# Two-layer decoder forward pass: latent attention, gated recurrence, convolutional FFN

A Trainium2 kernel in Tile, and a series of changes to it. Each change is traced through the code, then its result is given.

The kernel streams 6160 weight tiles of 128×128 from HBM on the sync queue, eight to a chunk, through four `raw` buffers. The scalar engine copies each chunk to a float32r high part, the vector engine subtracts it to get the low part, and `mm` issues three accumulating matmuls per tile into one PSUM tile. Every `mm` ends in `tick`, which counts down work queued with `later` and steps the background generators added with `add_bg`; norms, evacuations and the recurrence `hgrn` are woven between matmuls in this way. Semaphores are derived from the order in which the code traces reads and writes, so a reader traced before its writer is not made to wait for it. The tick counts therefore decide what each reader sees.

## The inputs

The reference program's inputs, by name, type and shape:

~~~text
x_prompt: float32 [1, 256, 2048]
x_sample: float32 [1, 64, 2048]
cache_mla_latent: float32 [1, 1, 512, 512]
cache_mla_krope: float32 [1, 1, 512, 64]
state_pool: float32 [1, 1, 15, 1024]
state_hgrn: float32 [1, 1, 16, 128, 128]
state_ffn_conv: float32 [2, 1, 2, 11264]
g_mix: float32 [2, 2048]
g_ffn: float32 [2, 2048]
g_final: float32 [2048]
w_in_a: float32 [1, 2048, 2112]
g_qa: float32 [1, 512]
w_qb: float32 [1, 512, 1536]
g_kva: float32 [1, 512]
w_uk: float32 [1, 512, 8, 128]
w_uv: float32 [1, 512, 8, 128]
w_pool: float32 [1, 4, 256, 256]
pool_scale: float32 [1, 1024]
w_out_a: float32 [1, 2048, 2048]
w_in_c: float32 [1, 2048, 8192]
lb_param: float32 [1, 2048]
g_onorm: float32 [1, 128]
w_out_c: float32 [1, 2048, 2048]
w_up: float32 [2, 2048, 11264]
conv_w: float32 [2, 3, 11264]
conv_b: float32 [2, 11264]
w_down: float32 [2, 5632, 2048]
~~~

## The kernel

This version passes the check below. Parts that the changes do not touch are left out, as marked.

~~~python
import numpy as np
import concourse.bacc as bacc
import concourse.bass as bass
import concourse.tile as tile
from concourse import mybir
from concourse.bass_utils import run_bass_kernel_spmd
F32 = mybir.dt.float32
F32R = mybir.dt.float32r
U8 = mybir.dt.uint8
AF = mybir.ActivationFunctionType
ALU = mybir.AluOpType
AX = mybir.AxisListType
P = 128
D = 2048
KD = D // P
LP, LS = 256, 64
T = LP + LS
PAST = 512
NKEY = T + PAST
DFF = 5632
MFF = DFF // P
QF = 11
NQ = MFF // QF
HEADS = 8
RD = 64
SCALE = (128 + RD) ** -0.5
CHEADS = 16
EPS = 1e-6
F_MIN = 1e-30
WINDOWS = (2, 4, 8, 16)
KEEP = 15
SUB = 8
CH = 8
RAW = 4
AHEAD = 3
NTILES = 6160
V_MIX, V_FFN, V_FIN, V_QA, V_KVA, V_PS, V_LB, V_ON, V_CNT, NV = 0, 32, 64, 80, 84, 88, 96, 112, 113, 129
LEVELS = (1, 2, 4, 8, 16, 32, 64)
class Trunk:
    def __init__(self, nc, tc, io):
        self.nc, self.tc, self.io = nc, tc, io
        self.order = []
        self.uid = 0
        self.pending = []
        self.bgs = []
        self.next_hi = self.next_lo = 0
    def name(self, s="t"):
        self.uid += 1
        return f"{s}{self.uid}"
    def psum(self):
        return self.ps.tile([P, 512], F32, tag="ps", name=self.name("ps"))
    def quad(self, dt=F32):
        return self.qp.tile([P, 4, T], dt, tag="q", name=self.name("q"))
    def tmp(self, tag, shape, dt=F32, bufs=2, pool=None):
        return (pool or self.tp).tile(shape, dt, tag=tag, bufs=bufs, name=self.name(tag))
    def load_chunk(self, c):
        if c * CH >= NTILES:
            return
        t = self.wp.tile([P, CH, P], F32, tag="raw", bufs=RAW, name=self.name("raw"))
        self.nc.sync.dma_start(t, self.io["w"][c].rearrange("p (t m) -> p t m", t=CH))
        self.raw[c] = t
    def warm(self, func):
        t = self.cp.tile([P, 1], F32, tag="warm", bufs=1, name=self.name("warm"))
        self.nc.scalar.activation(t, self.eps, func)
    def split_hi(self, s):
        per = CH // SUB
        c, o = s // per, (s % per) * SUB
        hi = self.wp.tile([P, SUB, P], F32R, tag="whi", bufs=AHEAD + 1, name=self.name("whi"))
        self.nc.scalar.copy(hi, self.raw[c][:, o:o + SUB])
        self.whl[s] = [hi, None]
    def split_lo(self, s):
        per = CH // SUB
        c, o = s // per, (s % per) * SUB
        lo = self.wp.tile([P, SUB, P], F32R, tag="wlo", bufs=AHEAD + 1, name=self.name("wlo"))
        self.nc.vector.tensor_tensor(lo, self.raw[c][:, o:o + SUB], self.whl[s][0].bitcast(F32), op=ALU.subtract)
        self.whl[s][1] = lo
        if o + SUB == CH:
            del self.raw[c]
            self.load_chunk(c + RAW)
    def split_ahead(self, hi, lo):
        last = NTILES // SUB - 1
        while self.next_hi <= min(hi, last):
            self.split_hi(self.next_hi)
            self.next_hi += 1
        while self.next_lo <= min(lo, last):
            self.split_lo(self.next_lo)
            self.next_lo += 1
    def next_w(self, key, k, m):
        n = len(self.order)
        self.order.append((key, k, m))
        s, i = divmod(n, SUB)
        if i == 0:
            self.whl.pop(s - 1, None)
            self.split_ahead(s + AHEAD, s + AHEAD - 1)
        if i == 5:
            self.split_ahead(-1, s + AHEAD)
        hi, lo = self.whl[s]
        self.wpos = hi, lo, i
        return hi[:, i], lo[:, i]
    def next_w2(self, key, k, m):
        self.next_w(key, k, m)
        self.next_w(key, k, m + 1)
        hi, lo, i = self.wpos
        assert i % 2 == 1
        return tuple(t[:, i - 1:i + 1].rearrange("p a m -> p (a m)") for t in (hi, lo))
    def later(self, tiles, fn):
        self.pending.append([tiles, fn])
    def flush(self):
        while self.pending:
            todo, self.pending = self.pending, []
            for _, fn in todo:
                fn()
    def tick(self):
        for e in self.pending:
            e[0] -= 1
        due = [e for e in self.pending if e[0] <= 0]
        if due:
            self.pending = [e for e in self.pending if e[0] > 0]
            for e in due:
                e[1]()
        for e in list(self.bgs):
            e[1] -= 1
            if e[1] <= 0:
                self.step_bg(e)
    def add_bg(self, gen, delay):
        self.bgs.append([gen, delay])
    def step_bg(self, e):
        try:
            e[1] = next(e[0])
        except StopIteration:
            self.bgs.remove(e)
    def drain_bg(self):
        while self.bgs:
            self.step_bg(self.bgs[0])
    def mm(self, acc, key, k, m, xs, first, last):
        wh, wl = self.next_w(key, k, m)
        xh, xl = xs
        t = self.nc.tensor
        t.matmul(acc, wh, xh, start=first, stop=False)
        t.matmul(acc, wh, xl, start=False, stop=False)
        t.matmul(acc, wl, xh, start=False, stop=last)
        self.tick()
    def gemm(self, key, ms, ks, xs, evac, first=1, rest=1, tail=0, on_k=None, before=None):
        groups = [ms[:first]]
        i = first
        while i < len(ms):
            groups.append(ms[i:i + rest])
            i += rest
        for gi, g in enumerate(groups):
            accs = [self.psum()[:, :T] for _ in g]
            if gi == 0 and tail:
                steps = [(j, k) for j in range(len(g)) for k in ks[:-tail]]
                steps += [(j, k) for j in range(len(g)) for k in ks[-tail:]]
            else:
                steps = [(j, k) for k in ks for j in range(len(g))]
            for j, k in steps:
                if gi == 0 and on_k is not None and j == 0:
                    on_k(k)
                self.mm(accs[j], key, k, g[j], xs(k), k == ks[0], k == ks[-1])
            if gi == 0 and before is not None:
                before()
            for j, m in enumerate(g):
                evac(m, accs[j])
    def split_scaled(self, hi, lo, src, g, wait=0):
        self.nc.scalar.activation(hi, src, AF.Copy, scale=g)
        self.soon(wait, lambda: self.nc.vector.scalar_tensor_tensor(
            lo, src, g, hi.bitcast(F32), op0=ALU.mult, op1=ALU.subtract))
    def split_plain(self, hi, lo, src, wait=0):
        self.nc.scalar.copy(hi, src)
        self.soon(wait, lambda: self.nc.vector.tensor_tensor(lo, src, hi.bitcast(F32), op=ALU.subtract))
    def soon(self, wait, fn):
        if wait:
            self.later(wait, fn)
        else:
            fn()
    def new_ssq(self):
        return self.cp.tile([P, T], F32, tag="ssq", bufs=2, name=self.name("ssq"))
    def add_sq(self, ssq, src, first, wait=0):
        nc = self.nc
        if first:
            nc.scalar.activation(ssq, src, AF.Square)
        else:
            sq = self.cp.tile([P, T], F32, tag="sq", bufs=2, name=self.name("sq"))
            nc.scalar.activation(sq, src, AF.Square)
            self.soon(wait, lambda: nc.vector.tensor_add(ssq, ssq, sq))
    def std(self, ssq, n):
        p = self.psum()[:, :T]
        self.nc.tensor.matmul(p, self.ones, ssq, start=True, stop=True)
        std = self.cp.tile([P, T], F32, tag="std", bufs=1, name=self.name("std"))
        self.nc.scalar.activation(std, p, AF.Sqrt, bias=self.eps, scale=1.0 / n)
        return std
    def rstd(self, std, tag="rstd", bufs=2):
        r = self.cp.tile([P, T], F32, tag=tag, bufs=bufs, name=self.name(tag))
        self.nc.vector.reciprocal(r, std)
        return r
    def vec(self, i):
        return self.vecs[:, i:i + 1]
    def xt(self, k):
        return self.x[k // 4][:, k % 4]
    def begin_norm(self, gbase):
        self.xh = [self.quad(F32R) for _ in range(4)]
        self.xl = [self.quad(F32R) for _ in range(4)]
        self.ssq = self.new_ssq()
        self.gbase = gbase
    def prep(self, k, wait=2):
        src = self.xt(k)
        self.split_scaled(self.xh[k // 4][:, k % 4], self.xl[k // 4][:, k % 4], src, self.vec(self.gbase + k), wait)
        self.add_sq(self.ssq, src, k == 0, wait)
    def end_norm(self):
        std = self.std(self.ssq, D)
        def end():
            self.r = self.rstd(std)
        self.later(3, end)
    def spread(self, held, evac, start, step):
        for i, (m, acc) in enumerate(held):
            self.later(start + step * i, lambda m=m, acc=acc: evac(m, acc))
    def xs(self, k):
        return self.xh[k // 4][:, k % 4], self.xl[k // 4][:, k % 4]
    def add_x(self, m, acc):
        self.nc.vector.tensor_add(self.xt(m), acc, self.xt(m))
    def run(self):
        nc, tc, io = self.nc, self.tc, self.io
        with (
            tc.tile_pool(name="cp", bufs=1) as self.cp,
            tc.tile_pool(name="wp", bufs=1) as self.wp,
            tc.tile_pool(name="qp", bufs=20) as self.qp,
            tc.tile_pool(name="ps", bufs=8, space=bass.MemoryType.PSUM) as self.ps,
        ):
            cp = self.cp
            self.eps = cp.tile([P, 1], F32, name="eps")
            nc.gpsimd.memset(self.eps, EPS)
            self.warm(AF.Sqrt)
            self.vecs = cp.tile([P, NV], F32, name="vecs")
            self.x = [self.quad() for _ in range(4)]
            self.raw, self.whl = {}, {}
            nc.gpsimd.dma_start(self.vecs, io["vecs"])
            self.first = []
            for i in range(2):
                t = self.wp.tile([P, CH, P], F32, tag="raw", bufs=RAW, name=self.name("raw"))
                src = io["w"][0].rearrange("p (t m) -> p t m", t=CH)
                nc.sync.dma_start(t[:, :CH // 2], src[:, i * CH // 2:(i + 1) * CH // 2])
                self.first.append(t)
                nc.sync.dma_start(self.x[0][:, i], io["x"][0, :, i])
            for k in range(2, 4):
                nc.sync.dma_start(self.x[0][:, k], io["x"][0, :, k])
            self.load_chunk(1)
            nc.sync.dma_start(self.x[1], io["x"][1])
            self.load_chunk(2)
            self.mats = cp.tile([P, 3, P], F32, name="mats")
            self.ones, self.ident, self.perm = (self.mats[:, i] for i in range(3))
            self.layer0()
            self.ffn(0, V_MIX + KD)
            self.layer1()
            self.ffn(1, None)
            self.final()
        assert len(self.order) == NTILES, len(self.order)
    def layer0(self):
        nc, tc, io = self.nc, self.tc, self.io
        with tc.tile_pool(name="l0", bufs=1) as self.tp:
            tp = self.tp
            self.latT = tp.tile([P, 4, NKEY], F32, name="latT")
            self.kpe = tp.tile([P, NKEY], F32, name="kpe")
            self.latn = tp.tile([P, 7, 512], F32, name="latn")
            self.rope = tp.tile([P, 2, T], F32, name="rope")
            self.misc = (
                (self.latT[:, :, T:], io["latT"]),
                (self.kpe[:, T:], io["kpe"]),
                (self.latn[LS:, 2], io["latn"][LS:, 0]), (self.latn[:, 3:], io["latn"][:, 1:]),
            )
            with tc.tile_pool(name="l0a", bufs=1) as self.sp:
                ys = self.project()
                self.flush()
            with tc.tile_pool(name="l0b", bufs=1) as self.sp:
                self.attention(ys)
    def project(self):
        nc, io = self.nc, self.io
        poolst = self.sp.tile([P, 8, KEEP], F32, name="poolst")
        poolout = self.sp.tile([P, 8, 2, KEEP], F32, name="poolout")
        def load_misc():
            for dst, src in (*self.misc, (poolst, io["poolst"])):
                nc.sync.dma_start(dst, src)
        self.later(50, load_misc)
        self.begin_norm(V_MIX)
        hi = self.wp.tile([P, SUB, P], F32R, tag="whi", bufs=AHEAD + 1, name="whi_first")
        lo = self.wp.tile([P, SUB, P], F32R, tag="wlo", bufs=AHEAD + 1, name="wlo_first")
        self.whl[0] = [hi, lo]
        self.next_hi = self.next_lo = 1
        for k in range(2):
            c = slice(k * SUB // 2, (k + 1) * SUB // 2)
            raw = self.first[k][:, :SUB // 2]
            nc.scalar.copy(hi[:, c], raw)
            self.prep(k, 0)
            nc.vector.tensor_tensor(lo[:, c], raw, hi[:, c].bitcast(F32), op=ALU.subtract)
            self.load_chunk(RAW - 1 + k)
            nc.sync.dma_start(self.x[2 + k], io["x"][2 + k])
        nc.sync.dma_start(self.mats, io["mats"])
        nc.sync.dma_start(self.rope, io["rope"])
        self.split_ahead(1, 1)
        self.prep(2, 0)
        def on_k(k):
            if k + 3 < KD:
                self.prep(k + 3)
        ckv = self.quad()
        st = {}
        def evac_kv(m, acc):
            if m == 0:
                st["ssq"] = self.new_ssq()
            nc.vector.tensor_tensor(ckv[:, m], acc, self.r, op=ALU.mult)
            self.add_sq(st["ssq"], ckv[:, m], m == 0, 2)
        pre = []
        self.gemm("kv", list(range(4)), list(range(KD)), self.xs, lambda m, acc: pre.append((m, acc)), first=4,
                  on_k=on_k)
        self.later(2, self.end_norm)
        self.spread(pre, evac_kv, 9, 4)
        def evac_rope(m, acc):
            kr = self.tmp("kr", [P, T], bufs=1)
            nc.vector.tensor_tensor(kr, acc, self.r, op=ALU.mult)
            self.later(4, lambda: self.rotate(kr, [(self.kpe[:, :T], slice(0, P))]))
            self.later(8, lambda: nc.gpsimd.dma_start(io["o_kpe"], self.kpe[:RD, :T]))
        self.gemm("rope", [0], list(range(KD)), self.xs, evac_rope)
        def lat_std():
            st["std"] = self.std(st["ssq"], 512)
        def lat_norm():
            rkv = self.rstd(st["std"], tag="rkv", bufs=1)
            for m in range(4):
                nc.vector.scalar_tensor_tensor(
                    self.latT[:, m, :T], ckv[:, m], self.vec(V_KVA + m), rkv, op0=ALU.mult, op1=ALU.mult)
            nc.gpsimd.dma_start(io["o_lat"], self.latT[:, :, :T])
            self.lath, self.latl = self.quad(F32R), self.quad(F32R)
            nc.scalar.copy(self.lath[:, :, :LP], self.latT[:, :, :LP])
            self.later(4, lambda: nc.vector.tensor_tensor(
                self.latl[:, :, :LP], self.latT[:, :, :LP], self.lath[:, :, :LP].bitcast(F32), op=ALU.subtract))
        def lat_tr(i, n):
            p = self.psum()
            for m in range(4):
                nc.tensor.transpose(p[:, m * P:(m + 1) * P], self.latT[:, m, i * P:(i + 1) * P], self.ident)
            nc.scalar.copy(self.latn[:n, i], p[:n])
        self.later(16, lat_std)
        self.later(20, lat_norm)
        for i, n in enumerate((P, P, LS)):
            self.later(40 + 4 * i, lambda i=i, n=n: lat_tr(i, n))
        cq = self.quad()
        sq = {}
        def evac_q(m, acc):
            if m == 0:
                sq["ssq"] = self.new_ssq()
                sq["h"], sq["l"] = self.quad(F32R), self.quad(F32R)
            nc.vector.tensor_tensor(cq[:, m], acc, self.r, op=ALU.mult)
            self.add_sq(sq["ssq"], cq[:, m], m == 0, 2)
            self.split_scaled(sq["h"][:, m], sq["l"][:, m], cq[:, m], self.vec(V_QA + m), 2)
        self.gemm("q", list(range(4)), list(range(KD)), self.xs, evac_q)
        def q_std():
            sq["std"] = self.std(sq["ssq"], 512)
        def q_norm():
            self.rq = self.rstd(sq["std"], tag="rq", bufs=1)
# ... lines 356 to 360 left out
        NE = KEEP + LP + KEEP + LS
# ... lines 362 to 389 left out
        def evac_p(m, acc):
            self.split_scaled(yh[m // 4][:, m % 4], yl[m // 4][:, m % 4], acc, self.vec(V_PS + m))
# ... lines 392 to 395 left out
        def ys(k):
            k -= 8
            return yh[k // 4][:, k % 4], yl[k // 4][:, k % 4]
# ... lines 399 to 413 left out
    def attention(self, yp):
        nc, tc, io = self.nc, self.tc, self.io
        def pool_half(a, b, **kw):
            self.gemm("wo_a", list(range(a, b)), list(range(8, 16)), yp, self.add_x, **kw)
# ... lines 418 to 427 left out
        pt = self.sp.tile([P, 11, P], F32, name="pt")
# ... lines 429 to 433 left out
            def evac_n(m, acc):
                q = self.tmp("qn", [P, T], pool=self.sp)
                nc.vector.tensor_tensor(q, acc, self.rq, op=ALU.mult)
                self.split_plain(qt[:, 0, m % 2], qt[:, 1, m % 2], q)
            def evac_r(m, acc):
                kr = self.tmp("kr", [P, T], bufs=1)
                nc.vector.tensor_tensor(kr, acc, self.rq, op=ALU.mult)
                b = bd[j % 2]
                self.later(5, lambda: self.rotate(
                    kr, [(b[0:64, :, 0:64], slice(0, 64)), (b[64:128, :, 64:128], slice(64, 128))]))
# ... lines 444 to 450 left out
                def evac_l(m, acc, hh=hh):
                    dst = ql[m // 2][:, m % 2, :, hh]
                    src = acc.rearrange("p (c q) -> p c q", q=64)
                    if m % 2:
                        nc.scalar.copy(dst, src)
                    else:
                        nc.vector.tensor_copy(dst, src)
# ... lines 458 to 463 left out
            def norm(u, v, o, n):
                if u == 4:
                    nc.vector.tensor_add(v[:, 4:5], v[:, 4:5], v[:, 5:6])
                nc.vector.reciprocal(v[:, 6:7], v[:, 4:5])
                nc.vector.tensor_scalar_mul(pq[:, o:o + n], pq[:, o:o + n], v[:, 6:7])
# ... lines 469 to 508 left out
        def part_e():
            oq = self.quad(F32R).rearrange("p a t -> p (a t)")[:, :1024].rearrange("p (s c) -> p s c", s=2)
            p = self.psum()
            for r in range(4):
                for kt in range(5):
                    nc.tensor.matmul(p[:, r * P:(r + 1) * P], self.latn[:, 2 + kt, r * P:(r + 1) * P],
                                     pt[:, kt if kt < 4 else 10], start=kt == 0, stop=kt == 4)
            self.split_plain(oq[:, 0], oq[:, 1], p)
            return oq.rearrange("p s (r c) -> p s r c", r=4)
# ... lines 518 to 520 left out
            def three(acc, xh, xl, w, r):
                nc.tensor.matmul(acc, xh, w[0], start=r == 0, stop=False)
                nc.tensor.matmul(acc, xl, w[0], start=False, stop=False)
                nc.tensor.matmul(acc, xh, w[1], start=False, stop=r == 3)
# ... lines 525 to 575 left out
        self.begin_norm(V_FFN)
        def evac(m, acc):
            self.add_x(m, acc)
            self.prep(m)
# ... lines 580 to 591 left out
    def ffn(self, l, next_g):
        nc, tc, io = self.nc, self.tc, self.io
        with tc.tile_pool(name=f"ffn{l}", bufs=1) as self.tp:
            cw = self.tp.tile([P, 2 * MFF, 6], F32, name=self.name("cw"))
            nc.gpsimd.dma_start(cw, io["conv"][l])
            cs = self.tp.tile([P, 2 * MFF, 2, 2], F32, name=self.name("cs"))
            NE = 4 + T
            held = {}
            def conv(m, acc):
                hx = self.tmp("hx", [P, NE], bufs=4)
                nc.gpsimd.memset(hx[:, 0:2], 0.0)
                nc.gpsimd.tensor_copy(hx[:, 2 + LP:4 + LP], cw[:, m, 4:6])
                nc.vector.tensor_tensor(hx[:, 2:2 + LP], acc[:, :LP], self.r[:, :LP], op=ALU.mult)
                nc.vector.tensor_tensor(hx[:, 4 + LP:], acc[:, LP:], self.r[:, LP:], op=ALU.mult)
                nc.gpsimd.tensor_copy(cs[:, m, 0], hx[:, LP:LP + 2])
                nc.gpsimd.tensor_copy(cs[:, m, 1], hx[:, NE - 2:])
                c = self.tmp("c", [P, NE - 2], bufs=4)
                nc.scalar.activation(c, hx[:, 2:], AF.Identity, bias=cw[:, m, 3:4], scale=cw[:, m, 2:3])
                return hx, c
            def taps(m, hx, c):
                nc.vector.scalar_tensor_tensor(c, hx[:, 1:NE - 1], cw[:, m, 1:2], c, op0=ALU.mult, op1=ALU.add)
                nc.vector.scalar_tensor_tensor(c, hx[:, :NE - 2], cw[:, m, 0:1], c, op0=ALU.mult, op1=ALU.add)
            def evac_up(m, acc):
                hx, c = conv(m, acc)
                def rest_a():
                    taps(m, hx, c)
                    s = self.tmp("sa", [P, NE - 2])
                    nc.scalar.activation(s, c, AF.Silu)
                    held[m] = s
                def rest_b(uh=uh, ul=ul):
                    taps(m, hx, c)
                    s = held.pop(m - MFF)
                    u = self.tmp("u", [P, T])
                    nc.vector.tensor_tensor(u[:, :LP], s[:, :LP], c[:, :LP], op=ALU.mult)
                    nc.vector.tensor_tensor(u[:, LP:], s[:, LP + 2:], c[:, LP + 2:], op=ALU.mult)
                    i = (m - MFF) % QF
                    self.split_plain(uh[i // 4][:, i % 4], ul[i // 4][:, i % 4], u, 2)
                self.later(3, rest_a if m < MFF else rest_b)
            for q in range(NQ):
                uh = [self.quad(F32R) for _ in range(3)]
                ul = [self.quad(F32R) for _ in range(3)]
                ms = [m for j in range(QF) for m in (q * QF + j, MFF + q * QF + j)]
                if q == 0:
                    pre = []
                    def hold(m, acc):
                        pre.append((m, acc))
                    self.later(26, self.end_norm)
                    self.gemm(f"up{l}", ms[:4], list(range(KD)), self.xs, hold, first=4)
                    self.spread(pre, evac_up, 1, 6)
                    self.gemm(f"up{l}", ms[4:], list(range(KD)), self.xs, evac_up)
                else:
                    self.gemm(f"up{l}", ms, list(range(KD)), self.xs, evac_up)
                last = q == NQ - 1
                if last:
                    nc.gpsimd.dma_start(io["o_conv"][l], cs)
                    if next_g is not None:
                        self.begin_norm(next_g)
                    else:
                        self.ssq = self.new_ssq()
                        self.later(40, lambda: self.warm(AF.Sqrt))
                def evac_down(m, acc):
                    self.add_x(m, acc)
                    if last:
                        if next_g is not None:
                            self.prep(m)
                        else:
                            self.add_sq(self.ssq, self.xt(m), m == 0)
                us = lambda k, q=q: (uh[(k - q * QF) // 4][:, (k - q * QF) % 4],
                                     ul[(k - q * QF) // 4][:, (k - q * QF) % 4])
                self.gemm(f"down{l}", list(range(KD)), list(range(q * QF, (q + 1) * QF)), us, evac_down,
                          first=2, tail=1)
            self.flush()
    def layer1(self):
        nc, tc, io = self.nc, self.tc, self.io
        with tc.tile_pool(name="l1", bufs=1) as self.tp:
            tp = self.tp
            self.masks = tp.tile([P, 8, P], U8, name="masks")
            t = self.tmp("hs", [P, 8, P], bufs=1)
            nc.gpsimd.dma_start(t, io["masks"])
            nc.gpsimd.tensor_copy(self.masks, t)
            self.qz = tp.tile([P, 2, P], F32, name="qz")
            nc.gpsimd.memset(self.qz, 0.0)
            self.vz = tp.tile([P, 2, P], F32, name="vz")
            nc.gpsimd.memset(self.vz, 0.0)
            lbs = tp.tile([P, 4, CHEADS], F32, name="lbs")
            lb, oml = lbs[:, 0], lbs[:, 1]
            e, rs = lbs[:, 2], lbs[:, 3]
            src = self.vecs[:, V_LB:V_LB + CHEADS]
            nc.vector.tensor_sub(e, src, src)
            nc.scalar.activation(e, e, AF.Exp)
            nc.vector.reciprocal(rs, e)
            nc.vector.tensor_mul(rs, e, rs)
            nc.vector.tensor_sub(lb, rs, rs)
# ... lines 685 to 687 left out
            self.ol = [self.quad(F32R) for _ in range(4)]
            cur = {}
            def evac(i, acc):
                pr, kind, hh = i // 8, i % 8 // 2, i % 2
                d = cur[pr]
                n = ("hf", "hq", "hv", "hg")[kind]
                if not hh:
                    d[n] = self.tmp(n, [P, 2 * T], bufs=2 if kind < 2 else 1)
                t = d[n]
                if not hh:
                    nc.vector.tensor_tensor(t[:, :T], acc, self.r, op=ALU.mult)
                    return
                nc.vector.tensor_tensor(t[:, T + LS:], acc[:, :LP], self.r[:, :LP], op=ALU.mult)
                nc.vector.tensor_tensor(t[:, T:T + LS], acc[:, LP:], self.r[:, LP:], op=ALU.mult)
                if kind == 2:
                    return
                s = self.tmp("hs", [P, 2 * T], bufs=1)
                nc.scalar.activation(s, t, AF.Sigmoid)
                def rest_f():
                    k = d["hk"] = self.tmp("hk", [P, 2 * T], bufs=2)
                    for j in range(2):
                        h, c = 2 * pr + j, slice(j * T, (j + 1) * T)
                        nc.vector.tensor_scalar(s[:, c], s[:, c], oml[:, h:h + 1], lb[:, h:h + 1],
                                                op0=ALU.mult, op1=ALU.add)
                    nc.vector.tensor_scalar_max(t, s, F_MIN)
                    nc.vector.tensor_scalar(k, s, -1.0, 1.0, op0=ALU.mult, op1=ALU.add)
                def rest_qg():
                    nc.vector.tensor_tensor(t, t, s, op=ALU.mult)
                self.later(5, rest_qg if kind else rest_f)
            ks = list(range(KD))
            for pr in range(CHEADS // 2):
                cur[pr] = {}
                ms = [8 * pr + i for i in range(8)]
                if pr == 0:
                    pre = []
                    self.later(26, self.end_norm)
                    self.gemm("in_c", ms[:4], ks, self.xs, lambda m, acc: pre.append((m, acc)), first=4)
                    self.spread(pre, evac, 1, 6)
                else:
                    self.gemm("in_c", ms[:4], ks, self.xs, evac)
                self.add_bg(self.hgrn(pr, cur[pr]), 34 if pr == 0 else 11)
                self.gemm("in_c", ms[4:], ks, self.xs, evac)
            ys = lambda k: (self.oh[k // 4][:, k % 4], self.ol[k // 4][:, k % 4])
            self.gemm("wo_c", list(range(KD)), list(range(8)), ys, self.add_x)
            self.drain_bg()
            self.begin_norm(V_FFN + KD)
            def evac2(m, acc):
                self.add_x(m, acc)
                self.prep(m)
            self.gemm("wo_c", list(range(KD)), list(range(8, 16)), ys, evac2)
            self.flush()
    def hgrn(self, pr, d):
        nc, io = self.nc, self.io
        NW = 5
        q, k, f = d["hq"], d["hk"], d["hf"]
        s0 = self.tmp("s0", [P, 2, P], bufs=1)
        nc.gpsimd.dma_start(s0, io["s0"][2 * pr:2 * pr + 2].rearrange("h d v -> d h v"))
        at = self.tmp("at", [P, NW, P], bufs=1)
        nc.gpsimd.memset(at, 0.0)
        def win(t, w):
            return t[:, w * P:(w + 1) * P]
        def five(fn):
            a, b = self.psum(), self.psum()
            for w in range(NW):
                fn(a[:, w * P:(w + 1) * P] if w < 4 else b[:, :P], w)
            return a.rearrange("p (w c) -> p w c", c=P), b[:, :P].rearrange("p (w c) -> p w c", c=P)
        def level(skip=None):
            def one(o, w):
                if w != skip:
                    nc.tensor.matmul(o, win(k, w), win(q, w), start=True, stop=True)
            return five(one)
        def place(i, p, skip=None):
            spans = ((0, 4, 0), (4, 5, 1)) if skip is None else ((0, 2, 0), (3, 4, 0), (4, 5, 1))
            for a, b, j in spans:
                src = p[j][:, a:b] if j == 0 else p[j]
                nc.vector.copy_predicated(at[:, a:b], self.masks[:, i:i + 1].to_broadcast([P, b - a, P]), src)
        def turn(src, name):
            dst = self.tmp(name, [P, NW, P], bufs=1)
            a, b = five(lambda o, w: nc.tensor.transpose(o, win(src, w), self.ident))
            nc.scalar.copy(dst[:, :4], a)
            nc.scalar.copy(dst[:, 4:], b)
            return dst
        p = level()
        yield 2
        nc.vector.tensor_tensor(q, q, f, op=ALU.mult)
        place(0, p)
        yield 4
        tot = f
        for i, hb in enumerate(LEVELS):
            p = level(2 if hb == 64 else None)
            yield 2
            nb = 2 * T // (2 * hb)
            qv, kv = (t.rearrange("p (b two h) -> p b two h", two=2, h=hb) for t in (q, k))
            tv = tot.rearrange("p (b two) -> p b two", two=2)
            for a, b in ((0, 2), (3, 5)) if hb == 64 else ((0, nb),):
                qs, kl = qv[:, a:b, 1], kv[:, a:b, 0]
                nc.vector.tensor_tensor(qs, qs, tv[:, a:b, 0:1].to_broadcast([P, b - a, hb]), op=ALU.mult)
                nc.vector.tensor_tensor(kl, kl, tv[:, a:b, 1:2].to_broadcast([P, b - a, hb]), op=ALU.mult)
            nt = self.tmp(f"tot{hb}", [P, nb], bufs=1)
            nc.vector.tensor_tensor(nt, tv[:, :, 0], tv[:, :, 1], op=ALU.mult)
            place(i + 1, p, 2 if hb == 64 else None)
            if hb == 32:
                ts = nt
            tot = nt
            yield 4
        kt = turn(k, "kt")
        nc.gpsimd.tensor_copy(self.qz[:, 0, :LS], q[:, LP:T])
        nc.gpsimd.tensor_copy(self.qz[:, 1, LS:], q[:, T:T + LS])
        yield 2
        vt = turn(d["hv"], "vt")
        yield 2
        nc.gpsimd.tensor_copy(self.vz[:LS, 0], vt[:LS, 2])
        nc.gpsimd.tensor_copy(self.vz[LS:, 1], vt[LS:, 2])
        yield 4
        sa, sb = self.psum(), self.psum()
        for j in range(2):
            for i in range(2):
                w = 3 * j + i
                nc.tensor.matmul(sa[:, (2 * i + j) * P:(2 * i + j + 1) * P], kt[:, w], vt[:, w], start=True, stop=True)
        nc.tensor.matmul(sb[:, :2 * P], kt[:, 2], self.vz.rearrange("p j v -> p (j v)"), start=True, stop=True)
        s1 = self.tmp("s1", [P, 2, P], bufs=1)
        so = self.tmp("so", [P, 2, 2, P], bufs=1)
        nc.scalar.copy(s1, sa[:, :2 * P].rearrange("p (j v) -> p j v", v=P))
        yield 2
        for j in range(2):
            nc.vector.scalar_tensor_tensor(so[:, j, 0], s1[:, j], tot[:, 3 * j + 1:3 * j + 2],
                                           sa[:, (2 + j) * P:(3 + j) * P], op0=ALU.mult, op1=ALU.add)
            nc.vector.scalar_tensor_tensor(so[:, j, 1], s0[:, j], ts[:, 4 + j:5 + j],
                                           sb[:, j * P:(j + 1) * P], op0=ALU.mult, op1=ALU.add)
        nc.gpsimd.dma_start(io["o_hgrn"][2 * pr:2 * pr + 2].rearrange("h d a v -> d h a v"), so)
        yield 3
        def out(o, w):
            nc.tensor.matmul(o, at[:, w], vt[:, w], start=True, stop=w in (0, 3))
            if w in (1, 4):
                nc.tensor.matmul(o, win(q, w), s1[:, w // 3], start=False, stop=True)
            if w == 2:
                for j in range(2):
                    nc.tensor.matmul(o, self.qz[:, j], s0[:, j], start=False, stop=j == 1)
# ... lines 826 to 851 left out
        for hi, lo, src in parts:
            nc.vector.tensor_tensor(lo, src, hi.bitcast(F32), op=ALU.subtract)
    def final(self):
        nc, io = self.nc, self.io
        r = self.rstd(self.std(self.ssq, D))
        for k in range(KD):
# ... lines 858 to 860 left out
            if k == 0:
                nc.sync.dma_start(io["o_y"][0, :, 0], self.x[0][:, 0])
            elif k % 2 == 0:
                eng = nc.scalar if k % 4 == 0 else nc.sync
                for c in ((k - 1, k),) if j else ((k - 1,), (k,)):
                    ii, jj = divmod(c[0], 4)
                    eng.dma_start(io["o_y"][ii, :, jj:jj + len(c)], self.x[ii][:, jj:jj + len(c)])
            elif k == KD - 1:
                nc.sync.dma_start(io["o_y"][i, :, j], self.x[i][:, j])
def constants():
    mats = np.zeros((P, 3, P), np.float32)
    mats[:, 0] = 1.0
    mats[:, 1] = np.eye(P, dtype=np.float32)
    for o in range(P):
        mats[o // 64 * 64 + (o % 64 + 32) % 64, 2, o] = 1.0
    inv = (10000.0 ** (-np.arange(0, RD, 2) / RD)).astype(np.float32)
    pos = np.concatenate([np.arange(LP), PAST + np.arange(LS)]).astype(np.float32)
    ang = (pos[:, None] * inv[None, :]).astype(np.float64)
    c, s = np.cos(ang).astype(np.float32).T, np.sin(ang).astype(np.float32).T
    rope = np.stack([np.concatenate([c, c, c, c]), np.concatenate([-s, s, -s, s])], axis=1)
    a = np.arange(P)
    masks = np.zeros((P, 8, P), np.float32)
    masks[:, 0] = np.eye(P)
    for i, hb in enumerate(LEVELS):
        sb, tb = a[:, None] // hb, a[None, :] // hb
        masks[:, i + 1] = (sb % 2 == 0) & (tb == sb + 1)
    return mats, np.ascontiguousarray(rope), masks
def columns(v):
    return np.asarray(v, np.float32).reshape(-1, P).T
def kernel(x_prompt, x_sample, cache_mla_latent, cache_mla_krope, state_pool, state_hgrn, state_ffn_conv,
           g_mix, g_ffn, g_final, w_in_a, g_qa, w_qb, g_kva, w_uk, w_uv, w_pool, pool_scale, w_out_a,
           w_in_c, lb_param, g_onorm, w_out_c, w_up, conv_w, conv_b, w_down):
    A = np.asarray
    mats, rope, masks = constants()
    xT = np.concatenate([A(x_prompt)[0], A(x_sample)[0]]).T
    cl, ck = A(cache_mla_latent)[0, 0], A(cache_mla_krope)[0, 0]
    sp = A(state_pool)[0, 0]
    sc = A(state_ffn_conv)[:, 0]
    cw, cb = A(conv_w), A(conv_b)
    conv = np.concatenate([cw, cb[:, None], sc], axis=1)
    wi = A(w_in_a)[0]
    wq = A(w_qb)[0].reshape(512, HEADS, 128 + RD)
    mat = {
        "q": wi[:, :512], "kv": wi[:, 512:1024], "rope": np.concatenate([wi[:, 1024:1088]] * 2, axis=1),
        "z": wi[:, 1088:],
        "qb": np.concatenate([wq[:, :, :128].reshape(512, -1), wq[:, :, 128:].reshape(512, -1)], axis=1),
        "wo_a": A(w_out_a)[0], "in_c": None, "wo_c": A(w_out_c)[0],
    }
    wc = A(w_in_c)[0].reshape(D, 4, CHEADS, P)
# ... lines 910 to 940 left out
    io = {n: nc.dram_tensor(n, a.shape, mybir.dt.from_np(a.dtype), kind="ExternalInput").ap() for n, a in ins.items()}
    io["w"] = nc.dram_tensor("w", (NTILES // CH, P, CH * P), F32, kind="ExternalInput").ap()
    for n, s in outs.items():
        io[n] = nc.dram_tensor(n, s, F32, kind="ExternalOutput").ap()
# ... lines 945 to 959 left out
    C = np.ascontiguousarray
# ... lines 961 to 968 left out
~~~

## The check

Each version is built for the chip and then run in the instruction-level simulator with its race detector on. The run must end, and the outputs must be finite and agree with the reference within bounds. A version can fail by a data race (a PSUM bank conflict among them), a semaphore race, a deadlock, NaN or inf, wrong values, a read of memory that it has not written, or a refusal by the build. The simulator fills memory that was never written with NaN and refuses most reads of bytes that still belong to an earlier tile. Tile gives a tile its slot at its first write; tiles of one tag take their slots in the order in which the code first writes them, while other ready work may be reordered; a deadlock over slots is found when the kernel is built.

## Change 1, to the kernel above

~~~diff
--- before.py
+++ after.py
@@ -243,10 +243,12 @@
                 nc.sync.dma_start(self.x[0][:, i], io["x"][0, :, i])
             for k in range(2, 4):
                 nc.sync.dma_start(self.x[0][:, k], io["x"][0, :, k])
-            self.load_chunk(1)
-            nc.sync.dma_start(self.x[1], io["x"][1])
-            self.load_chunk(2)
+            for i in range(1, 4):
+                if i < RAW - 1:
+                    self.load_chunk(i)
+                nc.sync.dma_start(self.x[i], io["x"][i])
             self.mats = cp.tile([P, 3, P], F32, name="mats")
+            nc.sync.dma_start(self.mats, io["mats"])
             self.ones, self.ident, self.perm = (self.mats[:, i] for i in range(3))
             self.layer0()
             self.ffn(0, V_MIX + KD)
@@ -262,6 +264,7 @@
             self.kpe = tp.tile([P, NKEY], F32, name="kpe")
             self.latn = tp.tile([P, 7, 512], F32, name="latn")
             self.rope = tp.tile([P, 2, T], F32, name="rope")
+            nc.sync.dma_start(self.rope, io["rope"])
             self.misc = (
                 (self.latT[:, :, T:], io["latT"]),
                 (self.kpe[:, T:], io["kpe"]),
@@ -292,9 +295,6 @@
             self.prep(k, 0)
             nc.vector.tensor_tensor(lo[:, c], raw, hi[:, c].bitcast(F32), op=ALU.subtract)
             self.load_chunk(RAW - 1 + k)
-            nc.sync.dma_start(self.x[2 + k], io["x"][2 + k])
-        nc.sync.dma_start(self.mats, io["mats"])
-        nc.sync.dma_start(self.rope, io["rope"])
         self.split_ahead(1, 1)
         self.prep(2, 0)
         def on_k(k):
~~~

This change issues the loads of `x[2]`, `x[3]`, `mats` and `rope` on the sync queue before `project`, instead of inside and after its first weight-split loop. Two things are to be checked: whether the `raw` tiles first written before `project` number no more than `RAW`, and whether `x[2]`, `x[3]`, `mats` and `rope` are each written, into slots free at that point, before their first read.

`self.first` takes two `raw` tiles, each loaded with half of chunk 0. The new loop runs `i` from 1 to 3 and calls `self.load_chunk(i)` only for `i < RAW - 1`, which is 1 and 2. That makes 2 + 2 = 4 tiles for `bufs=RAW` = 4 slots. The fifth comes from `self.load_chunk(RAW - 1 + k)` with `k` = 0, traced after the copy and the subtraction that read `self.first[0]`, so its slot is released by work that does not need the fifth tile.

`x[2]` and `x[3]` become the third and fourth tiles first written under tag `"q"`, which has 20 slots, so neither waits for a release. Their first readers are `prep(8)` and `prep(12)`, reached from `on_k(5)` and `on_k(9)` inside the `kv` gemm. `mats` has its own slot in `cp` and is first read through `self.ones` in `std`, after that gemm. `rope` is loaded before `project` is entered, and the first `self.rotate` is queued in `evac_rope`. Each load is traced ahead of its reader, and the reader waits for its completion.

Verdict: it passes the check.

Result: the version passed the check.

## Change 2, on top of change 1

~~~diff
--- before.py
+++ after.py
@@ -53,11 +53,14 @@
         return self.qp.tile([P, 4, T], dt, tag="q", name=self.name("q"))
     def tmp(self, tag, shape, dt=F32, bufs=2, pool=None):
         return (pool or self.tp).tile(shape, dt, tag=tag, bufs=bufs, name=self.name(tag))
-    def load_chunk(self, c):
+    def load_chunk(self, c, parts=1):
         if c * CH >= NTILES:
             return
         t = self.wp.tile([P, CH, P], F32, tag="raw", bufs=RAW, name=self.name("raw"))
-        self.nc.sync.dma_start(t, self.io["w"][c].rearrange("p (t m) -> p t m", t=CH))
+        src = self.io["w"][c].rearrange("p (t m) -> p t m", t=CH)
+        n = CH // parts
+        for i in range(parts):
+            self.nc.sync.dma_start(t[:, i * n:(i + 1) * n], src[:, i * n:(i + 1) * n])
         self.raw[c] = t
     def warm(self, func):
         t = self.cp.tile([P, 1], F32, tag="warm", bufs=1, name=self.name("warm"))
@@ -211,9 +214,10 @@
         def end():
             self.r = self.rstd(std)
         self.later(3, end)
-    def spread(self, held, evac, start, step):
+    def spread(self, held, evac, start=4, step=8):
+        self.later(start, self.end_norm)
         for i, (m, acc) in enumerate(held):
-            self.later(start + step * i, lambda m=m, acc=acc: evac(m, acc))
+            self.later(start + 7 + step * i, lambda m=m, acc=acc: evac(m, acc))
     def xs(self, k):
         return self.xh[k // 4][:, k % 4], self.xl[k // 4][:, k % 4]
     def add_x(self, m, acc):
@@ -233,20 +237,14 @@
             self.vecs = cp.tile([P, NV], F32, name="vecs")
             self.x = [self.quad() for _ in range(4)]
             self.raw, self.whl = {}, {}
-            nc.gpsimd.dma_start(self.vecs, io["vecs"])
-            self.first = []
-            for i in range(2):
-                t = self.wp.tile([P, CH, P], F32, tag="raw", bufs=RAW, name=self.name("raw"))
-                src = io["w"][0].rearrange("p (t m) -> p t m", t=CH)
-                nc.sync.dma_start(t[:, :CH // 2], src[:, i * CH // 2:(i + 1) * CH // 2])
-                self.first.append(t)
-                nc.sync.dma_start(self.x[0][:, i], io["x"][0, :, i])
-            for k in range(2, 4):
-                nc.sync.dma_start(self.x[0][:, k], io["x"][0, :, k])
+            nc.scalar.dma_start(self.vecs, io["vecs"])
+            nc.sync.dma_start(self.x[0][:, 0], io["x"][0, :, 0])
+            self.load_chunk(0, 2)
+            for k in range(1, 4):
+                nc.scalar.dma_start(self.x[0][:, k], io["x"][0, :, k])
             for i in range(1, 4):
-                if i < RAW - 1:
-                    self.load_chunk(i)
-                nc.sync.dma_start(self.x[i], io["x"][i])
+                self.load_chunk(i)
+                nc.scalar.dma_start(self.x[i], io["x"][i])
             self.mats = cp.tile([P, 3, P], F32, name="mats")
             nc.sync.dma_start(self.mats, io["mats"])
             self.ones, self.ident, self.perm = (self.mats[:, i] for i in range(3))
@@ -286,15 +284,16 @@
         self.begin_norm(V_MIX)
         hi = self.wp.tile([P, SUB, P], F32R, tag="whi", bufs=AHEAD + 1, name="whi_first")
         lo = self.wp.tile([P, SUB, P], F32R, tag="wlo", bufs=AHEAD + 1, name="wlo_first")
+        raw = self.raw[0]
         self.whl[0] = [hi, lo]
         self.next_hi = self.next_lo = 1
-        for k in range(2):
-            c = slice(k * SUB // 2, (k + 1) * SUB // 2)
-            raw = self.first[k][:, :SUB // 2]
-            nc.scalar.copy(hi[:, c], raw)
+        for k, a in ((0, 0), (1, SUB // 2)):
+            c = slice(a, a + SUB // 2)
+            nc.scalar.copy(hi[:, c], raw[:, c])
             self.prep(k, 0)
-            nc.vector.tensor_tensor(lo[:, c], raw, hi[:, c].bitcast(F32), op=ALU.subtract)
-            self.load_chunk(RAW - 1 + k)
+            nc.vector.tensor_tensor(lo[:, c], raw[:, c], hi[:, c].bitcast(F32), op=ALU.subtract)
+        del self.raw[0]
+        self.load_chunk(RAW)
         self.split_ahead(1, 1)
         self.prep(2, 0)
         def on_k(k):
@@ -310,8 +309,7 @@
         pre = []
         self.gemm("kv", list(range(4)), list(range(KD)), self.xs, lambda m, acc: pre.append((m, acc)), first=4,
                   on_k=on_k)
-        self.later(2, self.end_norm)
-        self.spread(pre, evac_kv, 9, 4)
+        self.spread(pre, evac_kv)
         def evac_rope(m, acc):
             kr = self.tmp("kr", [P, T], bufs=1)
             nc.vector.tensor_tensor(kr, acc, self.r, op=ALU.mult)
@@ -626,7 +624,7 @@
                     nc.vector.tensor_tensor(u[:, LP:], s[:, LP + 2:], c[:, LP + 2:], op=ALU.mult)
                     i = (m - MFF) % QF
                     self.split_plain(uh[i // 4][:, i % 4], ul[i // 4][:, i % 4], u, 2)
-                self.later(3, rest_a if m < MFF else rest_b)
+                self.later(2, rest_a if m < MFF else rest_b)
             for q in range(NQ):
                 uh = [self.quad(F32R) for _ in range(3)]
                 ul = [self.quad(F32R) for _ in range(3)]
@@ -635,9 +633,8 @@
                     pre = []
                     def hold(m, acc):
                         pre.append((m, acc))
-                    self.later(26, self.end_norm)
                     self.gemm(f"up{l}", ms[:4], list(range(KD)), self.xs, hold, first=4)
-                    self.spread(pre, evac_up, 1, 6)
+                    self.spread(pre, evac_up)
                     self.gemm(f"up{l}", ms[4:], list(range(KD)), self.xs, evac_up)
                 else:
                     self.gemm(f"up{l}", ms, list(range(KD)), self.xs, evac_up)
@@ -720,12 +717,11 @@
                 ms = [8 * pr + i for i in range(8)]
                 if pr == 0:
                     pre = []
-                    self.later(26, self.end_norm)
                     self.gemm("in_c", ms[:4], ks, self.xs, lambda m, acc: pre.append((m, acc)), first=4)
-                    self.spread(pre, evac, 1, 6)
+                    self.spread(pre, evac)
                 else:
                     self.gemm("in_c", ms[:4], ks, self.xs, evac)
-                self.add_bg(self.hgrn(pr, cur[pr]), 34 if pr == 0 else 11)
+                self.add_bg(self.hgrn(pr, cur[pr]), 54 if pr == 0 else 11)
                 self.gemm("in_c", ms[4:], ks, self.xs, evac)
             ys = lambda k: (self.oh[k // 4][:, k % 4], self.ol[k // 4][:, k % 4])
             self.gemm("wo_c", list(range(KD)), list(range(8)), ys, self.add_x)
~~~

This change reworks the start-up loads and chunk 0, moves `end_norm` into `spread` with later evacuations, shortens the `conv` delay and starts the first `hgrn` at 54 ticks. Two things are to be checked: whether all four `evac_kv` squares are in `st["ssq"]` when `lat_std` reads it, and whether both halves of `hq` are written and gated before the first `hgrn` step reads them.

Count ticks from the end of the `kv` gemm. `spread` queues `end_norm` at 4 and `evac_kv` at 4 + 7 + 8m: 11, 19, 27 and 35. For m > 0, `add_sq` with `wait` 2 defers the `tensor_add` into `st["ssq"]` to 21, 29 and 37. The `rope` gemm has one m and sixteen k, so it spends 16 ticks. `self.later(16, lat_std)` is called after it and falls at 32; `lat_norm` falls at 36. At 32 the sum holds three squares. The fourth is traced at 37, behind the matmul in `std`, so it is ordered after that read. `ckv[:, 3]` is written at 35, so `lat_norm` finds finite data but divides by a root that is too small, by √(3/4) if the blocks weigh alike.

In `layer1`, `spread` writes the halves of `hq` at 27 and 35, and `rest_qg` gates them at 40. `hgrn` first steps at 54, so this place holds.

The misscaled latent goes to `io["o_lat"]` and into attention, and all that is computed from it is wrong.

Verdict: it gives wrong values.

Result: the version gave wrong values.

~~~text
output 0 (1, 256, 2048): relative error 1.742e-01 (under 2e-2 is asked for); farthest at (0, 240, 1920): -2.047559976577759 for -0.9203643202781677
output 1 (1, 64, 2048): relative error 2.138e-01 (under 2e-2 is asked for); farthest at (0, 23, 429): -0.4772130250930786 for 0.7992313504219055
output 2 (1, 1, 256, 512): relative error 1.561e-01 (under 2e-2 is asked for); farthest at (0, 0, 28, 14): -5.714910984039307 for -4.875527381896973
output 3 (1, 1, 256, 64): relative error 2.560e-06 (under 2e-2 is asked for); farthest at (0, 0, 0, 62): 3.802449941635132 for 3.8024721145629883
output 4 (1, 1, 15, 1024): relative error 2.973e-06 (under 2e-2 is asked for); farthest at (0, 0, 2, 112): 3.2438642978668213 for 3.243889808654785
[cut]
~~~

## Change 3, on top of change 1

~~~diff
--- before.py
+++ after.py
@@ -53,11 +53,14 @@
         return self.qp.tile([P, 4, T], dt, tag="q", name=self.name("q"))
     def tmp(self, tag, shape, dt=F32, bufs=2, pool=None):
         return (pool or self.tp).tile(shape, dt, tag=tag, bufs=bufs, name=self.name(tag))
-    def load_chunk(self, c):
+    def load_chunk(self, c, parts=1):
         if c * CH >= NTILES:
             return
         t = self.wp.tile([P, CH, P], F32, tag="raw", bufs=RAW, name=self.name("raw"))
-        self.nc.sync.dma_start(t, self.io["w"][c].rearrange("p (t m) -> p t m", t=CH))
+        src = self.io["w"][c].rearrange("p (t m) -> p t m", t=CH)
+        n = CH // parts
+        for i in range(parts):
+            self.nc.sync.dma_start(t[:, i * n:(i + 1) * n], src[:, i * n:(i + 1) * n])
         self.raw[c] = t
     def warm(self, func):
         t = self.cp.tile([P, 1], F32, tag="warm", bufs=1, name=self.name("warm"))
@@ -211,9 +214,10 @@
         def end():
             self.r = self.rstd(std)
         self.later(3, end)
-    def spread(self, held, evac, start, step):
+    def spread(self, held, evac, start=4, step=8):
+        self.later(start, self.end_norm)
         for i, (m, acc) in enumerate(held):
-            self.later(start + step * i, lambda m=m, acc=acc: evac(m, acc))
+            self.later(start + 7 + step * i, lambda m=m, acc=acc: evac(m, acc))
     def xs(self, k):
         return self.xh[k // 4][:, k % 4], self.xl[k // 4][:, k % 4]
     def add_x(self, m, acc):
@@ -233,20 +237,14 @@
             self.vecs = cp.tile([P, NV], F32, name="vecs")
             self.x = [self.quad() for _ in range(4)]
             self.raw, self.whl = {}, {}
-            nc.gpsimd.dma_start(self.vecs, io["vecs"])
-            self.first = []
-            for i in range(2):
-                t = self.wp.tile([P, CH, P], F32, tag="raw", bufs=RAW, name=self.name("raw"))
-                src = io["w"][0].rearrange("p (t m) -> p t m", t=CH)
-                nc.sync.dma_start(t[:, :CH // 2], src[:, i * CH // 2:(i + 1) * CH // 2])
-                self.first.append(t)
-                nc.sync.dma_start(self.x[0][:, i], io["x"][0, :, i])
-            for k in range(2, 4):
-                nc.sync.dma_start(self.x[0][:, k], io["x"][0, :, k])
+            nc.scalar.dma_start(self.vecs, io["vecs"])
+            nc.sync.dma_start(self.x[0][:, 0], io["x"][0, :, 0])
+            self.load_chunk(0, 2)
+            for k in range(1, 4):
+                nc.scalar.dma_start(self.x[0][:, k], io["x"][0, :, k])
             for i in range(1, 4):
-                if i < RAW - 1:
-                    self.load_chunk(i)
-                nc.sync.dma_start(self.x[i], io["x"][i])
+                self.load_chunk(i)
+                nc.scalar.dma_start(self.x[i], io["x"][i])
             self.mats = cp.tile([P, 3, P], F32, name="mats")
             nc.sync.dma_start(self.mats, io["mats"])
             self.ones, self.ident, self.perm = (self.mats[:, i] for i in range(3))
@@ -286,15 +284,16 @@
         self.begin_norm(V_MIX)
         hi = self.wp.tile([P, SUB, P], F32R, tag="whi", bufs=AHEAD + 1, name="whi_first")
         lo = self.wp.tile([P, SUB, P], F32R, tag="wlo", bufs=AHEAD + 1, name="wlo_first")
+        raw = self.raw[0]
         self.whl[0] = [hi, lo]
         self.next_hi = self.next_lo = 1
-        for k in range(2):
-            c = slice(k * SUB // 2, (k + 1) * SUB // 2)
-            raw = self.first[k][:, :SUB // 2]
-            nc.scalar.copy(hi[:, c], raw)
+        for k, a in ((0, 0), (1, SUB // 2)):
+            c = slice(a, a + SUB // 2)
+            nc.scalar.copy(hi[:, c], raw[:, c])
             self.prep(k, 0)
-            nc.vector.tensor_tensor(lo[:, c], raw, hi[:, c].bitcast(F32), op=ALU.subtract)
-            self.load_chunk(RAW - 1 + k)
+            nc.vector.tensor_tensor(lo[:, c], raw[:, c], hi[:, c].bitcast(F32), op=ALU.subtract)
+        del self.raw[0]
+        self.load_chunk(RAW)
         self.split_ahead(1, 1)
         self.prep(2, 0)
         def on_k(k):
@@ -310,8 +309,7 @@
         pre = []
         self.gemm("kv", list(range(4)), list(range(KD)), self.xs, lambda m, acc: pre.append((m, acc)), first=4,
                   on_k=on_k)
-        self.later(2, self.end_norm)
-        self.spread(pre, evac_kv, 9, 4)
+        self.spread(pre, evac_kv)
         def evac_rope(m, acc):
             kr = self.tmp("kr", [P, T], bufs=1)
             nc.vector.tensor_tensor(kr, acc, self.r, op=ALU.mult)
@@ -626,7 +624,7 @@
                     nc.vector.tensor_tensor(u[:, LP:], s[:, LP + 2:], c[:, LP + 2:], op=ALU.mult)
                     i = (m - MFF) % QF
                     self.split_plain(uh[i // 4][:, i % 4], ul[i // 4][:, i % 4], u, 2)
-                self.later(3, rest_a if m < MFF else rest_b)
+                self.later(2, rest_a if m < MFF else rest_b)
             for q in range(NQ):
                 uh = [self.quad(F32R) for _ in range(3)]
                 ul = [self.quad(F32R) for _ in range(3)]
@@ -635,9 +633,8 @@
                     pre = []
                     def hold(m, acc):
                         pre.append((m, acc))
-                    self.later(26, self.end_norm)
                     self.gemm(f"up{l}", ms[:4], list(range(KD)), self.xs, hold, first=4)
-                    self.spread(pre, evac_up, 1, 6)
+                    self.spread(pre, evac_up)
                     self.gemm(f"up{l}", ms[4:], list(range(KD)), self.xs, evac_up)
                 else:
                     self.gemm(f"up{l}", ms, list(range(KD)), self.xs, evac_up)
@@ -720,12 +717,11 @@
                 ms = [8 * pr + i for i in range(8)]
                 if pr == 0:
                     pre = []
-                    self.later(26, self.end_norm)
                     self.gemm("in_c", ms[:4], ks, self.xs, lambda m, acc: pre.append((m, acc)), first=4)
-                    self.spread(pre, evac, 1, 6)
+                    self.spread(pre, evac)
                 else:
                     self.gemm("in_c", ms[:4], ks, self.xs, evac)
-                self.add_bg(self.hgrn(pr, cur[pr]), 34 if pr == 0 else 11)
+                self.add_bg(self.hgrn(pr, cur[pr]), 32 if pr == 0 else 11)
                 self.gemm("in_c", ms[4:], ks, self.xs, evac)
             ys = lambda k: (self.oh[k // 4][:, k % 4], self.ol[k // 4][:, k % 4])
             self.gemm("wo_c", list(range(KD)), list(range(8)), ys, self.add_x)
~~~

This change reworks the start-up loads and chunk 0, moves `end_norm` into `spread` with later evacuations, shortens the `conv` delay and starts the first `hgrn` at 32 ticks. Two things are to be checked: whether all four `evac_kv` squares are in `st["ssq"]` when `lat_std` reads it, and whether both halves of `hq` are written and gated before the first `hgrn` step reads them.

Count from the end of the `kv` gemm. `spread` puts `evac_kv` at 11, 19, 27 and 35, and the last `tensor_add` into `st["ssq"]` at 37. `lat_std` is queued for 16 ticks after the 16-tick `rope` gemm, at 32, and so sums three squares of four. This is a fault, but the result is finite and would show only when the outputs are compared.

In `layer1`, count from the end of the first `in_c` gemm. `spread` runs `evac` at 11, 19, 27 and 35. The third call writes `t[:, :T]` of `hq`, columns 0 to 319, at 27; the fourth writes columns 320 to 639 at 35, and `rest_qg` gates them at 40. `self.add_bg(self.hgrn(pr, cur[pr]), 32 if pr == 0 else 11)` takes its first step at 32. That step runs `level()`, whose matmuls read `win(q, w)` for five windows of 128 columns. Window 2 covers 256 to 383, so from column 320 on it reads bytes `hq` has not written. No write has been traced for it to wait on. `l1` is opened after `l0` and `ffn0` are closed, so the bytes can still belong to an earlier tile, and the simulator refuses the read, ending the run before any comparison.

Verdict: it reads memory that it has not written, or goes out of bounds.

Result: the version read memory that it had not written, or went out of bounds.

~~~text
RuntimeError: Attempt to read data for sbuf tensor hq1924_13820 (id: 1609) accessed memory that's potentially conflicting with
  - latn_102 (line 263, 
~~~

## Change 4, on top of change 1

~~~diff
--- before.py
+++ after.py
@@ -233,7 +233,7 @@
             self.vecs = cp.tile([P, NV], F32, name="vecs")
             self.x = [self.quad() for _ in range(4)]
             self.raw, self.whl = {}, {}
-            nc.gpsimd.dma_start(self.vecs, io["vecs"])
+            nc.scalar.dma_start(self.vecs, io["vecs"])
             self.first = []
             for i in range(2):
                 t = self.wp.tile([P, CH, P], F32, tag="raw", bufs=RAW, name=self.name("raw"))
@@ -242,11 +242,11 @@
                 self.first.append(t)
                 nc.sync.dma_start(self.x[0][:, i], io["x"][0, :, i])
             for k in range(2, 4):
-                nc.sync.dma_start(self.x[0][:, k], io["x"][0, :, k])
+                nc.scalar.dma_start(self.x[0][:, k], io["x"][0, :, k])
             for i in range(1, 4):
                 if i < RAW - 1:
                     self.load_chunk(i)
-                nc.sync.dma_start(self.x[i], io["x"][i])
+                nc.scalar.dma_start(self.x[i], io["x"][i])
             self.mats = cp.tile([P, 3, P], F32, name="mats")
             nc.sync.dma_start(self.mats, io["mats"])
             self.ones, self.ident, self.perm = (self.mats[:, i] for i in range(3))
@@ -626,7 +626,7 @@
                     nc.vector.tensor_tensor(u[:, LP:], s[:, LP + 2:], c[:, LP + 2:], op=ALU.mult)
                     i = (m - MFF) % QF
                     self.split_plain(uh[i // 4][:, i % 4], ul[i // 4][:, i % 4], u, 2)
-                self.later(3, rest_a if m < MFF else rest_b)
+                self.later(2, rest_a if m < MFF else rest_b)
             for q in range(NQ):
                 uh = [self.quad(F32R) for _ in range(3)]
                 ul = [self.quad(F32R) for _ in range(3)]
@@ -635,7 +635,7 @@
                     pre = []
                     def hold(m, acc):
                         pre.append((m, acc))
-                    self.later(26, self.end_norm)
+                    self.later(16, self.end_norm)
                     self.gemm(f"up{l}", ms[:4], list(range(KD)), self.xs, hold, first=4)
                     self.spread(pre, evac_up, 1, 6)
                     self.gemm(f"up{l}", ms[4:], list(range(KD)), self.xs, evac_up)
@@ -720,7 +720,7 @@
                 ms = [8 * pr + i for i in range(8)]
                 if pr == 0:
                     pre = []
-                    self.later(26, self.end_norm)
+                    self.later(16, self.end_norm)
                     self.gemm("in_c", ms[:4], ks, self.xs, lambda m, acc: pre.append((m, acc)), first=4)
                     self.spread(pre, evac, 1, 6)
                 else:
~~~

This change moves the `vecs` load and most `x` loads to the scalar queue, runs `rest_a` and `rest_b` after two ticks, and runs `end_norm` 16 ticks into the first gemm of `ffn` and of `layer1`. Two things are to be checked: whether `self.ssq` holds all sixteen squares when `end_norm` reads it, and whether `held`, `uh` and `ul` are filled before `rest_b` and the down gemm read them.

`prep` defers each square's addition to `self.ssq` by `wait=2` ticks. Before `in_c` the squares come from `evac_down`, and before `up1` from `evac2`; both gemms are followed by `self.flush()`, which runs all that is pending. Before `up0` they come from layer 0's `evac`, whose two-tick deferrals are queued ahead of the 16 set in `ffn`. So all sixteen are in when `end_norm` runs at tick 16 of a 64-tick gemm. Its PSUM tile is the fifth beside four accumulators, with eight slots. `self.r` exists at 19, before the first held evacuation at 65. The moved loads keep their places in the trace, so their readers still wait for them.

Held `evac_up` calls fall at 1, 7, 13 and 19 after that gemm, and their rests at 3, 9, 15 and 21, so `held[0]` and `held[1]` are set six ticks before they are popped. Direct groups are 16 ticks apart, so `rest_a` precedes its `rest_b` by 16. The last `rest_b` fills `uh` at tick 2 of the down gemm and `ul` at tick 4. With `first=2, tail=1`, that k is read only after 2 × 10 = 20 other steps.

Verdict: it passes the check.

Result: the version passed the check.

## Change 5, to the kernel above

~~~diff
--- before.py
+++ after.py
@@ -35,7 +35,7 @@
 AHEAD = 3
 NTILES = 6160
 V_MIX, V_FFN, V_FIN, V_QA, V_KVA, V_PS, V_LB, V_ON, V_CNT, NV = 0, 32, 64, 80, 84, 88, 96, 112, 113, 129
-LEVELS = (1, 2, 4, 8, 16, 32, 64)
+LEVELS = (2, 4, 8, 16, 32, 64)
 class Trunk:
     def __init__(self, nc, tc, io):
         self.nc, self.tc, self.io = nc, tc, io
@@ -665,8 +665,8 @@
         nc, tc, io = self.nc, self.tc, self.io
         with tc.tile_pool(name="l1", bufs=1) as self.tp:
             tp = self.tp
-            self.masks = tp.tile([P, 8, P], U8, name="masks")
-            t = self.tmp("hs", [P, 8, P], bufs=1)
+            self.masks = tp.tile([P, 5, P], U8, name="masks")
+            t = self.tmp("hs", [P, 2 * T], bufs=1).rearrange("p (i c) -> p i c", c=P)
             nc.gpsimd.dma_start(t, io["masks"])
             nc.gpsimd.tensor_copy(self.masks, t)
             self.qz = tp.tile([P, 2, P], F32, name="qz")
@@ -751,30 +751,48 @@
             for w in range(NW):
                 fn(a[:, w * P:(w + 1) * P] if w < 4 else b[:, :P], w)
             return a.rearrange("p (w c) -> p w c", c=P), b[:, :P].rearrange("p (w c) -> p w c", c=P)
-        def level(skip=None):
-            def one(o, w):
-                if w != skip:
-                    nc.tensor.matmul(o, win(k, w), win(q, w), start=True, stop=True)
-            return five(one)
-        def place(i, p, skip=None):
-            spans = ((0, 4, 0), (4, 5, 1)) if skip is None else ((0, 2, 0), (3, 4, 0), (4, 5, 1))
-            for a, b, j in spans:
-                src = p[j][:, a:b] if j == 0 else p[j]
-                nc.vector.copy_predicated(at[:, a:b], self.masks[:, i:i + 1].to_broadcast([P, b - a, P]), src)
+        def level(kk):
+            return five(lambda o, w: nc.tensor.matmul(o, win(kk, w), win(q, w), start=True, stop=True))
+        def wide(hb):
+            p, n = self.psum(), 0
+            for w in range(NW):
+                if hb == 64 and w == 2:
+                    continue
+                qs = win(q, w).rearrange("p (b two h) -> p b two h", two=2, h=hb)[:, :, 1]
+                o = p[:P - hb, n * 64:(n + 1) * 64].rearrange("p (b h) -> p b h", h=hb)
+                nc.tensor.matmul(o, win(k, w)[:, :P - hb], qs, start=True, stop=True)
+                n += 1
+            return p[:, :n * 64].rearrange("p (w c) -> p w c", c=64)
+        def place(i, p):
+            for a, b, j in ((0, 4, 0), (4, 5, 1)):
+                nc.vector.copy_predicated(at[:, a:b], self.masks[:, i:i + 1].to_broadcast([P, b - a, P]), p[j])
         def turn(src, name):
             dst = self.tmp(name, [P, NW, P], bufs=1)
             a, b = five(lambda o, w: nc.tensor.transpose(o, win(src, w), self.ident))
             nc.scalar.copy(dst[:, :4], a)
             nc.scalar.copy(dst[:, 4:], b)
             return dst
-        p = level()
+        def pairs(t):
+            return t.rearrange("p (b two) -> p b two", two=2)
+        q2, k2, f2 = pairs(q), pairs(k), pairs(f)
+        k0 = self.tmp("hs", [P, 2 * T], bufs=1)
+        rf = self.tmp("on", [P, T], bufs=1)
+        nc.vector.reciprocal(rf, f2[:, :, 1])
+        nc.scalar.copy(pairs(k0)[:, :, 0], k2[:, :, 0])
         yield 2
-        nc.vector.tensor_tensor(q, q, f, op=ALU.mult)
+        nc.vector.tensor_tensor(pairs(k0)[:, :, 1], k2[:, :, 1], rf, op=ALU.mult)
+        nc.vector.tensor_tensor(q2[:, :, 1], q2[:, :, 1], f2[:, :, 1], op=ALU.mult)
+        yield 6
+        p = level(k0)
+        tot = self.tmp("tot1", [P, T], bufs=1)
+        nc.vector.tensor_tensor(tot, f2[:, :, 0], f2[:, :, 1], op=ALU.mult)
+        nc.vector.tensor_tensor(k2[:, :, 0], k2[:, :, 0], f2[:, :, 1], op=ALU.mult)
+        yield 2
+        nc.vector.tensor_tensor(q2, q2, f2[:, :, 0:1].to_broadcast([P, T, 2]), op=ALU.mult)
         place(0, p)
         yield 4
-        tot = f
         for i, hb in enumerate(LEVELS):
-            p = level(2 if hb == 64 else None)
+            p = wide(hb) if hb >= 32 else level(k)
             yield 2
             nb = 2 * T // (2 * hb)
             qv, kv = (t.rearrange("p (b two h) -> p b two h", two=2, h=hb) for t in (q, k))
@@ -785,9 +803,16 @@
                 nc.vector.tensor_tensor(kl, kl, tv[:, a:b, 1:2].to_broadcast([P, b - a, hb]), op=ALU.mult)
             nt = self.tmp(f"tot{hb}", [P, nb], bufs=1)
             nc.vector.tensor_tensor(nt, tv[:, :, 0], tv[:, :, 1], op=ALU.mult)
-            place(i + 1, p, 2 if hb == 64 else None)
-            if hb == 32:
+            if hb == 64:
+                for j in range(2):
+                    nc.scalar.copy(at[:hb, 3 * j:3 * j + 2, hb:], p[:hb, 2 * j:2 * j + 2])
+            elif hb == 32:
+                for j in range(2):
+                    c = slice(2 * j * hb, (2 * j + 1) * hb)
+                    nc.scalar.copy(at[c, :, c.stop:c.stop + hb], p[c, :, j * hb:(j + 1) * hb])
                 ts = nt
+            else:
+                place(i + 1, p)
             tot = nt
             yield 4
         kt = turn(k, "kt")
@@ -879,9 +904,9 @@
     c, s = np.cos(ang).astype(np.float32).T, np.sin(ang).astype(np.float32).T
     rope = np.stack([np.concatenate([c, c, c, c]), np.concatenate([-s, s, -s, s])], axis=1)
     a = np.arange(P)
-    masks = np.zeros((P, 8, P), np.float32)
-    masks[:, 0] = np.eye(P)
-    for i, hb in enumerate(LEVELS):
+    masks = np.zeros((P, 5, P), np.float32)
+    masks[:, 0] = (a[:, None] // 2 == a[None, :] // 2) & (a[:, None] <= a[None, :])
+    for i, hb in enumerate(LEVELS[:4]):
         sb, tb = a[:, None] // hb, a[None, :] // hb
         masks[:, i + 1] = (sb % 2 == 0) & (tb == sb + 1)
     return mats, np.ascontiguousarray(rope), masks
~~~

This change folds the diagonal and first level of `hgrn` into one pair step using `k0` and `rf`, and computes levels 32 and 64 with `wide` and scalar copies. Two things are to be checked: whether `k0` and `rf` hold the `hs` and `on` slots only while no other tile needs them, and whether the copies fill exactly the `at` cells those levels' masks selected.

For `pr` > 0, count from `add_bg`. The gate's `s` holds the one `"hs"` slot until `rest_qg` at tick 5. `k0` is first written at 11 and last read by `level(k0)` at 19; the next `"hs"` tile is written by the hg `evac` at 64. For `pr` 0 the figures are 24, 34, 42 and 64. `rf` is written in the first step and read once, two ticks later, by the multiply into `k0`, so its release needs no other `"on"` tile. Both tiles give their slots back in time. In `level(k0)` the odd keys carry 1/f and the odd queries f, so these cancel on the diagonal, and mask 0 keeps the causal cells of each pair.

The old level-64 mask selected rows 0–63, columns 64–127, with window 2 skipped. `wide(64)` packs windows 0, 1, 3, 4 as blocks 0 to 3, and the copies send blocks `2 * j` and `2 * j + 1` to windows `3 * j` and `3 * j + 1`. At level 32 the copies fill rows 0–31, columns 32–63 and rows 64–95, columns 96–127, the mask's two blocks. The five outputs take 320 of a bank's 512 columns; by the Trainium skill's PSUM page `first_mm` clears bits, not data, and none accumulates.

Verdict: it passes the check.

Result: the version passed the check.
